# A change to a kernel

A Trainium2 kernel in raw Bass. Each change is traced through the code before it is run; then its result is given, and at the end why.

## The inputs

From the reference program:

~~~python
D_MODEL = 1024
BATCH = 1
SEQ = 128
DEPTH = 2
DEC_BATCH = 1
DEC_SEQ = 512
PAST_LEN = 128
GRID_W = 64
N_HEADS = 8
HEAD_K = 128
HEAD_V = 128
HK = N_HEADS * HEAD_K
HV = N_HEADS * HEAD_V
QKV_W = 2 * HK + HV
N_PROJ = QKV_W + HV + 4 * N_HEADS
CONV_K = 5
CHUNK = 64
POOL_WINDOWS = (2, 4, 8, 16)
N_POOL_GROUPS = 4
GC = D_MODEL // N_POOL_GROUPS
D_FF = 2816
N_EXPERTS = 8
TOP_K = 2
D_FF_E = 1408
N_DN = (DEPTH + 1) // 2
N_POOL = DEPTH // 2
N_DENSE = (DEPTH + 1) // 2
N_MOE = DEPTH // 2
ALPHA = (2.0 * DEPTH) ** 0.25
BETA_INIT = (8.0 * DEPTH) ** -0.25
EPS = 1e-6
kernel_name = 'hybrid_deltanet_pool_dit_step'
_drawn_inputs = setup_inputs
def setup_inputs(seed: int = 0) -> dict:
    key = jax.random.key(seed)
    ks = jax.random.split(key, 32)
    f32 = jnp.float32
    def nrm(k, shape, s):
        return jax.random.normal(k, shape, f32) * s
    dt = jnp.exp(jax.random.uniform(ks[12], (N_DN, 2, N_HEADS), f32, math.log(1e-3), math.log(1e-1)))
    return {
        'x_prompt': nrm(ks[0], (BATCH, SEQ, D_MODEL), 1.0),
        'x_sample': nrm(ks[1], (DEC_BATCH, DEC_SEQ, D_MODEL), 1.0),
        'state_dn': nrm(ks[2], (DEC_BATCH, N_DN, 2, N_HEADS, HEAD_K, HEAD_V), 0.1),
        'c': nrm(ks[3], (DEC_BATCH, D_MODEL), 1.0),
        'c_ctx': nrm(ks[4], (D_MODEL,), 1.0),
        'ada_w': nrm(ks[5], (DEPTH, D_MODEL, 6 * D_MODEL), 0.5 * D_MODEL ** -0.5),
        'ada_b': nrm(ks[6], (DEPTH, 6 * D_MODEL), 0.02),
        'ln_g': 1.0 + nrm(ks[7], (DEPTH, 2, D_MODEL), 0.02),
        'ln_b': nrm(ks[8], (DEPTH, 2, D_MODEL), 0.02),
        'dn_w_in': nrm(ks[9], (N_DN, D_MODEL, N_PROJ), D_MODEL ** -0.5),
        'dn_conv': nrm(ks[10], (N_DN, CONV_K, QKV_W), CONV_K ** -0.5),
        'dn_a_log': jnp.log(jax.random.uniform(ks[11], (N_DN, 2, N_HEADS), f32, 1.0, 16.0)),
        'dn_dt_bias': dt + jnp.log(-jnp.expm1(-dt)),
        'dn_norm_g': 1.0 + nrm(ks[13], (N_DN, HEAD_V), 0.02),
        'dn_w_out': nrm(ks[14], (N_DN, HV, D_MODEL), HV ** -0.5 * BETA_INIT),
        'pool_w': nrm(ks[15], (N_POOL, N_POOL_GROUPS, GC, GC), GC ** -0.5 * BETA_INIT),
        'pool_b': nrm(ks[16], (N_POOL, D_MODEL), 0.02),
        'pool_scale': 1.0 + nrm(ks[17], (N_POOL, D_MODEL), 0.02),
        'ffn_w_gu': nrm(ks[18], (N_DENSE, D_MODEL, 2 * D_FF), D_MODEL ** -0.5),
        'ffn_w_down': nrm(ks[19], (N_DENSE, D_FF, D_MODEL), D_FF ** -0.5 * BETA_INIT),
        'moe_router': nrm(ks[20], (N_MOE, D_MODEL, N_EXPERTS), D_MODEL ** -0.5),
        'moe_w_gu': nrm(ks[21], (N_MOE, N_EXPERTS, D_MODEL, 2 * D_FF_E), D_MODEL ** -0.5),
        'moe_w_down': nrm(ks[22], (N_MOE, N_EXPERTS, D_FF_E, D_MODEL), D_FF_E ** -0.5 * BETA_INIT),
    }
def setup_inputs(seed=0):
    import zlib
    import numpy as np
    out = dict(_drawn_inputs(seed))
    spreads = {}
    factors = {'state_dn': 8.0, 'dn_norm_g': 8.0, 'pool_b': 8.0, 'pool_scale': 8.0}
    for name, (base, spread) in spreads.items():
        noise = np.random.default_rng([zlib.crc32(name.encode()), seed]).standard_normal(out[name].shape)
        drawn = base * np.exp(spread * noise) if base else spread * noise
        out[name] = __import__('jax').numpy.asarray(drawn.astype(out[name].dtype))
    for name, factor in factors.items():
        out[name] = (out[name] * factor).astype(out[name].dtype)
    return out
~~~

## The kernel

This version passes the check below. Parts that the changes do not touch are left out, as marked.

~~~python
from contextlib import ExitStack
import numpy as np
import concourse.bass as bass
from concourse import mybir
F32 = mybir.dt.float32
F32R = mybir.dt.float32r
I32 = mybir.dt.int32
U32 = mybir.dt.uint32
ALU = mybir.AluOpType
ACT = mybir.ActivationFunctionType
AX = mybir.AxisListType
P = 128
D = 1024
KD = D // P
T = 5
NT = T * P
H = 8
# ... lines 18 to 20 left out
WINDOWS = (2, 4, 8, 16)
ALPHA = (2.0 * 2) ** 0.25
EPS = 1e-6
RING = 3
# ... lines 25 to 32 left out
ORDER = (1, 0, 2, 3)
PROJ = (5, 7)
UNITS = 8
# ... lines 36 to 39 left out
IDENT, LT, ONES = range(3)
POOL = 3
N_CONST = POOL + 2 * len(WINDOWS)
LE, GE, GT = range(N_CONST, N_CONST + 3)
LEVEL = GT + 1
HB = P // 2
IDC = LEVEL + LEVELS - 1
N_ALL = IDC + 1
def shape_constants():
# ... lines 49 to 65 left out
    for kind, seg in enumerate((P, GRID_W)):
        for g, w in enumerate(WINDOWS):
            for t in range(P):
                base = t // seg * seg
                lo, hi = max(t - w // 2, base), min(t - w // 2 + w, base + seg)
# ... lines 71 to 73 left out
class Ring:
    def __init__(self):
        self.base = 0
    def slot(self, k):
        return (self.base + k) % RING
    def loaded(self, k, i=0, per=0):
        return 32 * ((self.base + k) // RING + 1) + i * (32 * (per // RING))
# ... lines 81 to 95 left out
def backbone(nc, A, out_prompt, out_sample, out_state, mod_dram, xs_dram, ys_dram, xpark, combo_dram):
    with ExitStack() as ctx:
        def sb(name, shape, dt=F32):
            return ctx.enter_context(nc.sbuf_tensor(name, shape, dt))
        def sem(name):
            return ctx.enter_context(nc.semaphore(name))
        ctx_all = ctx
        ctx = ExitStack()
# ... lines 104 to 108 left out
        ctx = ctx_all
        cm = sb("cm", [P, N_CONST, P])
        x = sb("x", [P, T, D])
        ctx = ExitStack()
        wring_lo = sb("wring_lo", [P, RING, 4, 512], F32R)
        ctx.close()
# ... lines 115 to 121 stand in the diff
        wab = sb("wab", [P, KD, 32])
        rw = sb("rw", [P, KD, 8])
        dtb = sb("dtb", [P, 16])
        alog = sb("alog", [P, 16])
        ngcol = sb("ngcol", [P, 1])
        gates5 = sb("gates5", [P, 12, T, 16])
        ss = sb("ss", [P, 8, T])
        mhalf = sb("mhalf", [P, T])
        lnst = sb("lnst", [P, T, 2, 6])
        lnmv = sb("lnmv", [P, T, 2])
        rstd = sb("rstd", [P, 2, T])
        ln0_raw = sb("ln0_raw", [P, 6, KD])
        ln0_combo = sb("ln0_combo", [P, 4, KD])
        ctx = ExitStack()
        late_mod = sb("late_mod", [P, 2, 512])
        ctx.close()
        ctx = ctx_all
        rt = sb("rt", [P, 12, T, 8])
        before = sb("before", [P, 3, T, 12])
        cnt = sb("cnt", [P, 4, 24])
# ... lines 142 to 146 left out
        zeros = sb("zeros", [P, 256])
        ctx = ExitStack()
        cmd = sb("cmd", [P, N_ALL - N_CONST, P])
# ... lines 150 to 152 left out
        xh = sb("xh", [P, KD, NT], F32R)
        xl = sb("xl", [P, KD, NT], F32R)
        cv = sb("cv", [P, 4, 644])
        big = sb("big", [P, H * NT + 2 * NT])
# ... lines 157 to 162 stand in the diff
        sb("below_span_low", [P, 3864])
        span_low = sb("span_low", [P, 2, NT], F32R)
# ... lines 165 to 167 left out
        ctx = ExitStack()
# ... lines 169 to 177 left out
        ctx = ExitStack()
# ... lines 179 to 183 left out
        ctx = ExitStack()
# ... lines 185 to 202 left out
        ctx = ExitStack()
# ... lines 204 to 213 left out
        ctx = ctx_all
        xs_stage = x
        def carve(buf, off, n, **dims):
            ap = buf[:, off:off + n]
            if not dims:
                return ap
# ... lines 220 to 225 stand in the diff
        offd = carve(spare, 0, 2 * NC, d=2, t=NC)
        vt = carve(spare, 640, 2 * NC, d=2, t=NC)
        inv = carve(spare, 1280, 2 * NC, d=2, t=NC)
# ... lines 229 to 237 left out
        xT = carve(scratch, 1944, KD * NT, k=KD, t=NT)
# ... lines 239 to 260 left out
        def mod_acc(g):
            return oT[:, MOD_HOME[g], 0:512] if g < 4 else late_mod[:, g - 4, :]
# ... lines 263 to 266 left out
        def chunk_hi(q):
            return odd_chunk_hi if q % 2 else even_chunk_hi
        def chunk_of(buf, q):
            return buf[:, (KD + q) % RING, 0:2, :].rearrange("p a (b n) -> p (a b) n", n=P)
# ... lines 271 to 274 left out
        PP = [ctx.enter_context(nc.psum_tensor(f"pp{i}", [P, 1024], F32)) for i in range(4)]
        def bank(i):
            return PP[i // 2][:, 512 * (i % 2):512 * (i % 2) + 512]
        names = """consts_in x_in small_in once_ps cond_ready ada_ps ada_sb bias_in mod_out mod_zero
# ... lines 279 to 282 left out
            s_upd sp_ready state_in state_out sqo_done sso_done rno_step og_step ogT_ps oT_ready res_ps res_step
            ln_step ln_rstd poolT_ps poolT_sb pool_ps route_step route_act final_out pool_const
# ... lines 285 to 291 stand in the diff
        F = [{n: sem(f"{n}{l}") for n in ("gu_ps", "sil_done", "h_done", "hT_ps", "hTh_ready", "hTl_ready",
                                          "down_ps", "half_done", "y_copied", "y_out", "xs_in", "xsT_ps",
                                          "xTh_ready", "xTl_ready") if l or n not in ("xs_in", "y_out")} for l in range(2)]
        slot_split = [sem(f"slot_split_{half}") for half in ("first", "second")]
# ... lines 296 to 304 left out
        ident = cm[:, IDENT, :]
# ... lines 306 to 316 left out
        AB0, SPA, SPB, G_, BETA, EG, EK, EL, EKB, TMP, MINUS_EG, T2 = range(12)
        LB, G_LOW = AB0, T2
# ... lines 319 to 341 left out
        def _(sp):
            ring = Ring()
# ... lines 344 to 349 stand in the diff
                if n:
                    return [(dst[:, 0:n, :], src[:, 0:n, :]), (dst[:, n:2 * n, :], src[:, n:2 * n, :])]
                return [(dst[:, :, 0:w], src[:, :, 0:w]), (dst[:, :, w:2 * w], src[:, :, w:2 * w])]
            def fill(k, parts, i=0, per=0, l=None):
                if l is None:
                    sp.wait_ge(S["slot_free"], ring.freed(k, i, per))
                if l == 0 and i == 0 and k < RING:
                    sp.wait_ge(S["slot_free"], ring.freed(k))
                elif l and isinstance(i, int) and i == 0 and 0 < k < RING:
                    sp.wait_ge(S["slot_free"], 2 * (ring_of[0].base + k) + 2 * RING)
                for half, pieces in enumerate(parts(ring.slot(k))):
                    if l is not None:
# ... lines 362 to 384 stand in the diff
                    dst = chunk_of(wring, q)
                    return [quarters(dst[:, 4 * a:4 * a + 4, :], A["dn_w_in"][hd + KD * c][:, 4 * a:4 * a + 4, :])
                            for a in range(2)]
                fill(q, parts)
            def ada_loads(lo, hi):
                for i in range(lo, hi):
                    layer, c0 = MOD_GROUPS[1 + i // 16]
                    k, half = i // 2 % KD, i % 2
                    if i >= RING:
                        sp.wait_ge(S["ada_ps"], 1 + (i - RING) // 2 + 1)
                    sp.dma_start(ada_buf(i), A["ada_w"][layer][k * P:(k + 1) * P, c0 + 1024 * half:c0 + 1024 * half + 1024]
                                 .rearrange("p (b n) -> p b n", b=2)).then_inc(ada_in[i % RING], 16)
            out_ring = Ring()
            out_ring.base = KD + CHUNKS * H
            def out_load(k, half, n, h):
                s = out_ring.slot(k)
                for dst, src in quarters(wring[:, s, 2 * half:2 * half + 2, :],
                                         A["dn_w_out"][0].rearrange("(k p) n -> p k n", p=P)[:, h:h + 2, 512 * n:512 * n + 512]):
                    sp.dma_start(dst, src).then_inc(slot_loaded[s][half], 16)
            def out_skip(k, half):
# ... lines 405 to 412 stand in the diff
            for hd in range(H):
                for b, ahead in enumerate((2, 3, None, 4, 5)):
                    i = 2 * (BURSTS * hd + b) + RING
# ... lines 416 to 419 left out
                    elif ahead and q < CHUNKS * H + RING:
                        k = q - CHUNKS * H
                        sp.wait_ge(S["slot_free"], 2 * (KD + CHUNKS * H + k + 1))
                        out_load(k, 0, 0, 2 * k)
            sp.wait_ge(S["ada_ps"], 1 + BURSTS * H)
# ... lines 425 to 445 left out
            def expert_fill(l, e, k, gu_w, down_w):
                if k < 12:
                    j, a = k // 2, k % 2
                    w = 512 if j < 5 else 256
                    def parts(s):
                        src = [gu_w[4 * j + 2 * a + b] if j < 5 else gu_w[20 + a][:, 512 * b:512 * b + 512] for b in range(2)]
# ... lines 452 to 533 left out
            for k in range(2):
                for split in slot_split:
                    sp.wait_ge(split, k + 1 + 18 * 8 + 36)
                for half in slot_loaded[ring.slot(k)]:
                    sp.sem_inc(half, 32)
# ... lines 539 to 547 left out
        def _(pe):
            ring = Ring()
            pe.sem_inc(S["slot_free"], 2 * RING)
            def slot(k, i=0, per=0):
                for half in slot_loaded[ring.slot(k)]:
# ... lines 553 to 597 stand in the diff
                return slice(HB * t, HB * t + HB)
# ... lines 599 to 602 left out
            def project(h, lo, hi):
                for i in range(lo, hi):
                    pos, k = i // UNITS, i % UNITS
                    b0, b1 = proj_banks(h, pos)
                    q = CHUNKS * h + pos
                    if k == 0:
                        if pos == 0:
                            pe.wait_ge(S["chunk_low_pool"], h + 1)
                        else:
                            pe.wait_ge(S["chunk_low_dve"], 3 * h + pos)
                        if pos == 0 and h:
                            pe.wait_ge(S["ex_ready"], 2 * h)
# ... lines 615 to 621 stand in the diff
                                           start=(k == 0 and n == 0), stop=(k == KD - 1 and n == 2))
                            if k == 0 and (pos or h == 1) and n == 0 and side == 0:
                                mm.then_inc(S["slot_free"], 2)
                    if k == KD - 1:
                        mm.then_inc(S["q_k_v_ps"], 1)
            def mod_burst(b):
                k, out = b % KD, bank(1 + 2 * (b % 2))
                for i in (2 * b, 2 * b + 1):
                    pe.wait_ge(ada_in[i % RING], 16 * (i // RING + 1))
                if b >= 2:
                    pe.wait_ge(S["ada_sb"], b)
# ... lines 633 to 865 left out
            def scan(h):
# ... lines 867 to 911 left out
                solve(h, 4)
# ... lines 913 to 920 stand in the diff
            for kind, (mf, mb) in enumerate(((LE, GE), (GT, LT), (ONES, ONES))):
                pe.matmul(cum[:, kind, :, 0:8], cmat(mf), gf, start=True, stop=True)
                mm = pe.matmul(cum[:, kind, :, 8:16], cmat(mb), gb, start=True, stop=True)
            mm.then_inc(S["once_ps"], 1)
# ... lines 925 to 962 left out
            pe.sem_inc(S["slot_free"], 4)
# ... lines 964 to 975 left out
            pe.sem_inc(S["slot_free"], 4)
# ... lines 977 to 1175 left out
            pe.sem_inc(S["slot_free"], 4)
# ... lines 1177 to 1211 left out
        def _(pool):
# ... lines 1213 to 1264 left out
            def k_decayed(h, d):
# ... lines 1266 to 1268 left out
                elif d == 0:
                    pool.wait_ge(S["gate_step"], 12)
                pool.tensor_tensor(per_tile(kdec(d)), per_tile(kn), col_bc(gcol(EKB, d, h)), ALU.mult)\
# ... lines 1272 to 1278 stand in the diff
            gate_masks(0)
            k_scale(0)
            chunk_low(CHUNKS)
# ... lines 1282 to 1377 left out
        def _(act):
            act.sem_inc(S["oT_ready"], 1)
            act.sem_inc(S["state_out"], 1)
            for l in range(2):
                for n in ("hTh_ready", "xTh_ready", "y_copied"):
                    act.sem_inc(F[l][n], 1)
            act.sem_inc(F[1]["y_out"], 1)
            act.wait_ge(S["once_ps"], 1)
            act.wait_ge(S["mod_zero"], 2)
            act.activation(cs[:, :, 0:2], PP[3][:, 0:16].rearrange("p (r k) -> p k r", r=2), ACT.Silu)\
                .then_inc(S["cond_ready"], 1)
            def load_bias(g):
                layer, c0 = MOD_GROUPS[g]
                for r in range(2):
                    act.dma_start(mod_rows(g, r), A["ada_b"][layer][c0:c0 + 2048].rearrange("(j n) -> j n", n=512))\
                        .then_inc(S["bias_in"], 16)
            def store_mod(g):
                layer, c0 = MOD_GROUPS[g]
                act.wait_ge(S["ada_sb"], 1 + last_burst(g))
                for r in range(2):
# ... lines 1398 to 1440 stand in the diff
                    act.wait_ge(S["conv_step"], 15 * (h - 1) + 5 * (pos + 1))
                else:
                    act.wait_ge(S["pool_const"], 2)
# ... lines 1444 to 1447 left out
                act.activation(cbuf[:, c, 6 + HALF:6 + NT], bank(b1)[:, 0:HALF], ACT.Copy).then_inc(S["conv_in"], 1)
            def z_silu(h, side):
# ... lines 1450 to 1455 left out
                src = bank(3) if h else bank(side)
# ... lines 1457 to 1547 left out
            def scan(h):
# ... lines 1549 to 1588 left out
                if h + 2 < H:
                    chunk_high(CHUNKS * (h + 2) + 1)
# ... lines 1591 to 1601 stand in the diff
            k_squares(0)
            conv_silu(0, 1)
            act.wait_ge(S["gate_step"], 11)
# ... lines 1605 to 1763 left out
            for t in range(T):
# ... lines 1765 to 1767 left out
                act.activation(pT[:, t % 2, :], PP[t % 2][:, :], ACT.Copy).then_inc(S["poolT_sb"], 1)
            def first_high(k, s):
                act.wait_ge(slot_loaded[ring_of[1].slot(k)][s], ring_of[1].loaded(k))
# ... lines 1771 to 1774 left out
            for t in range(T):
                if t == 3:
                    first_high(1, 0)
                    first_high(1, 1)
# ... lines 1779 to 1789 stand in the diff
            ffn(1)
# ... lines 1791 to 1796 left out
            for t in range(T):
                for i in range(2):
                    act.activation(gate_diag[:, t, i, :], ident, ACT.Copy, scale=gates2[:, i, t:t + 1]).then_inc(S["end_act"], 1)
            for t in range(T):
                square_sum(t)
        @block.vector
# ... lines 1803 to 1855 stand in the diff
            bc16 = lambda a: a.rearrange("p (o h) -> p o h", o=1).to_broadcast([P, T, 16])
            gstep(dve.tensor_tensor(gates5[:, T2, :, :], abv[:, :, 0:16], bc16(dtb[:, :]), ALU.add))
            gstep(dve.scalar_tensor_tensor(gates5[:, SPA, :, :], gates5[:, T2, :, :], -1.0, gates5[:, T2, :, :], ALU.mult, ALU.max))
            dve.wait_ge(S["gate_act"], 4)
# ... lines 1860 to 1866 left out
            dve.wait_ge(S["gate_act"], 5)
            gstep(dve.tensor_scalar(gates5[:, LB, :, :], gates5[:, LB, :, :], -1.0, None, ALU.mult))
            def conv(h, pos, lo, hi):
                c = ORDER[pos]
                a = cv_of(c, h)
                for j in range(lo, hi):
                    wcol = convw[:, j, h + 8 * c:h + 8 * c + 1]
                    if j == 0:
# ... lines 1875 to 1880 left out
                        ins = dve.tensor_scalar(a, cbuf[:, c, 0:644], wcol, None, ALU.mult)
                    else:
                        dve.wait_ge(S["conv_step"], 15 * h + (5 * pos + j))
                        ins = dve.scalar_tensor_tensor(a, cbuf[:, c, j:j + 644], wcol, a, ALU.mult, ALU.add)
# ... lines 1885 to 2024 left out
            def scan(h):
# ... lines 2026 to 2097 left out
                if nx:
                    a_blocks(h + 1, 1)
# ... lines 2100 to 2108 stand in the diff
            dve.wait_ge(S["gate_act"], 6)
            gstep(dve.tensor_tensor(gates5[:, EKB, :, :], gates5[:, BETA, :, :], gates5[:, EK, :, :], ALU.mult))
            gstep(dve.tensor_scalar(gates5[:, MINUS_EG, :, :], gates5[:, EG, :, :], -1.0, None, ALU.mult))
# ... lines 2112 to 2119 left out
            res_n = [0]
            def rstep(ins):
# ... lines 2122 to 2128 stand in the diff
                dve.wait_ge(S["res_ps"], T * n + t + 1)
                v = rstep(dve.tensor_tensor(tmp, bank(out_bank(n, t)), g1_rows[1 if t else 0][:, cols], ALU.mult))
# ... lines 2131 to 2133 left out
                dve.bn_stats(lnst[:, t, n, :], x[:, t, cols]).then_inc(S["ln_step"], 1)
            def h_row(t):
# ... lines 2136 to 2141 left out
                dve.scalar_tensor_tensor(h, x[:, t, :], lnmv[:, t, 0:1], sc2[:, r, :], ALU.subtract, ALU.mult).then_inc(S["h_tiles"], 1)
# ... lines 2143 to 2151 left out
            def add_y(e, a, t):
                b = t if a == 0 or t > 1 else 5 + t
                i = (2 * e + a) * T + t
                cols = slice(512 * a, 512 * a + 512)
# ... lines 2156 to 2328 left out
                dve.scalar_tensor_tensor(xt, xt, lnmv[:, t, 0:1], ag_row, ALU.subtract, ALU.mult).then_inc(S["x2_step"], 1)
                dve.wait_ge(S["x2_step"], 2 * t + 1)
                dve.wait_ge(S["pool_ps"], t + 1)
                dve.scalar_tensor_tensor(xt, xt, rstd[:, 1, t:t + 1], PP[2 + t % 2][:, :], ALU.mult, ALU.add).then_inc(S["x2_step"], 1)
# ... lines 2333 to 2362 left out
            def rts(ins):
                step[0] += 1
                ins.then_inc(S["route_step"], 1)
# ... lines 2366 to 2368 left out
            c8 = lambda a: a.to_broadcast([P, T, 8])
            w8 = slice(4, 12)
            for k in range(2):
# ... lines 2372 to 2378 stand in the diff
            rts(dve.tensor_tensor(rt[:, E_, :, :], lg, c8(rt[:, SUM, :, 0:1]), ALU.subtract))
            dve.wait_ge(S["route_act"], 1)
# ... lines 2381 to 2384 left out
            dve.wait_ge(S["pool_const"], 4)
# ... lines 2386 to 2402 left out
            rts(dve.tensor_tensor(rt[:, SEL, :, :], rt[:, TOP, :, :], rt[:, SECOND, :, :], ALU.add))
            rsync()
# ... lines 2405 to 2411 stand in the diff
            over = flat[:, 320:360].rearrange("p (e i) -> p e i", e=8)
# ... lines 2413 to 2463 left out
                dve.scalar_tensor_tensor(xt, xt, lnmv[:, t, 0:1], norm_row(0), ALU.subtract, ALU.mult).then_inc(S["x2_step"], 1)
                dve.wait_ge(S["x2_step"], 2 * T + 2 * t + 1)
                dve.scalar_tensor_tensor(xt, xt, rstd[:, 1, t:t + 1], norm_row(1), ALU.mult, ALU.add).then_inc(S["x2_step"], 1)
# ... lines 2467 to 2496 left out
_INS = ["x_prompt", "x_sample", "state_dn", "c", "c_ctx", "ada_w", "ada_b", "ln_g", "ln_b", "dn_w_in", "dn_conv",
        "dn_a_log", "dn_dt_bias", "dn_norm_g", "dn_w_out", "pool_w", "pool_b", "pool_scale", "ffn_w_gu",
        "ffn_w_down", "moe_router", "moe_w_gu", "moe_w_down"]
def kernel(**inputs):
    import numpy as _np
    import concourse.bacc as _bacc
    from concourse.bass_utils import run_bass_kernel_spmd as _run
# ... lines 2504 to 2516 stand in the diff
    A["consts"] = nc.dram_tensor("in_consts", arrays["in_consts"].shape, F32, kind="ExternalInput").ap()
    outs = [nc.dram_tensor(n, s, F32, kind="ExternalOutput").ap()
            for n, s in (("y_prompt", (1, P, D)), ("y_sample", (1, 4 * P, D)), ("new_state", (1, 1, 2, H, P, P)))]
    scratch = [nc.dram_tensor(n, s, F32, kind="Internal").ap()
# ... lines 2521 to 2525 left out
~~~

## The check

Each version is built for the chip and then run in the instruction-level simulator with its race detector on. The run must end, and the outputs must be finite and agree with the reference within bounds. A version can fail by a data race, a semaphore race, a deadlock, NaN or inf, wrong values, a read of memory that it has not written, or a refusal by the build. The simulator fills memory that was never written with NaN and refuses most reads of bytes that still belong to an earlier tile.

## Change 1, to the kernel above

~~~diff
--- before.py
+++ after.py
@@ -115,7 +115,7 @@
         ctx = ctx_all
         wring = sb("wring", [P, RING, 4, 512])
         modcol = sb("modcol", [P, 2, 2, KD])
-        condr = sb("condr", [16, P])
+        condr = sb("condr", [32, P])
         cs = sb("cs", [P, KD, 32])
         convr = sb("convr", [120, P])
         convw = sb("convw", [P, 5, 24])
@@ -157,6 +157,10 @@
         scratch = sb("scratch", [P, 15388])
         strict_mask = sb("strict_mask", [P, 2, P], F32R)
         g_high = sb("g_high", [P, T, 16], F32R)
+        ctx.close()
+        ctx = ExitStack()
+        sb("below_first_low", [P, (N_ALL - N_CONST) * P + 6 * P + 2 * KD * NT + 4 * 644])
+        first_low = sb("first_low", [P, KD, P], F32R)
         ctx.close()
         ctx = ExitStack()
         sb("below_scratch", [P, (N_ALL - N_CONST) * P + 6 * P + 2 * KD * NT + 4 * 644 + H * NT + 2 * NT])
@@ -220,6 +224,10 @@
             names = " ".join(dims)
             return ap.rearrange(f"p ({names}) -> p {names}", **dims)
         oT = carve(big, 0, H * NT, h=H, t=NT)
+        first_chunk = carve(big, 0, KD * P, k=KD, c=P)
+        first_rows_sb = carve(big, 2 * NT, 512, i=2, c=256)
+        pick_rows = rstd[:, 0, 0:2]
+        first_bias = lnst.rearrange("p t a b -> p (t a b)")[:, 0:2 * KD].rearrange("p (w k) -> p w k", w=2)
         kn, rhs = carve(big, H * NT, NT), carve(big, H * NT + NT, 2 * P, d=2, t=P)
         NC = T * HB
         spare = x[:, :, :].rearrange("p t d -> p (t d)")
@@ -285,7 +293,7 @@
             xt_upper xs_zero slot_hi hrow_ready xs_scattered x_parked x_back hcol_ps hcol_ready tbl_ready y_in
             end_rows end_act end_res end_out g1_in ln0_rows_in g2_in ln0_in h_tiles
             ln0_x ffn_res ksum raw_in combo_step mid_rows_in gs_in pool_bias_in h2_rows_in
-            a2_in pw_scaled x2_step """.split()
+            a2_in pw_scaled x2_step first_ps first_sb """.split()
         S = {n: sem(n) for n in names}
         slot_loaded = [[sem(f"slot_loaded{i}_{half}") for half in ("first", "second")] for i in range(RING)]
         ada_in = [sem(f"ada_in{i}") for i in range(RING)]
@@ -344,6 +352,7 @@
             sp.dma_start(cm[:, 0:POOL, :], A["consts"][:, 0:POOL, :]).then_inc(S["consts_in"], 16)
             sp.dma_start(condr[0:8, :], A["c_ctx"].rearrange("(k p) -> k p", p=P)).then_inc(S["small_in"], 16)
             sp.dma_start(condr[8:16, :], A["c"][0].rearrange("(k p) -> k p", p=P)).then_inc(S["small_in"], 16)
+            sp.dma_start(condr[16:32, :], A["ada_b"][0][0:2 * D].rearrange("(k p) -> k p", p=P)).then_inc(S["small_in"], 16)
             sp.dma_start(convr[:, :], A["dn_conv"][0].rearrange("j (c p) -> (j c) p", p=P)).then_inc(S["small_in"], 16)
             def quarters(dst, src):
                 n, w = dst.shape[1] // 2, dst.shape[2] // 2
@@ -362,23 +371,18 @@
                         sp.wait_ge(slot_split[half], k + 1 + i * per + 36 * l)
                     for dst, src in pieces:
                         sp.dma_start(dst, src).then_inc(slot_loaded[ring.slot(k)][half], 16)
-            def rows2048(k):
+            def first_columns(k):
                 def parts(s):
-                    return [quarters(wring[:, s, 2 * a:2 * a + 2, :],
-                                     A["ada_w"][0][k * P:(k + 1) * P, 1024 * a:1024 * a + 1024].rearrange("p (b n) -> p b n", b=2))
-                            for a in range(2)]
+                    src = A["ada_first"][k].rearrange("p (a n) -> p a n", a=4)
+                    return [quarters(wring[:, s, 2 * a:2 * a + 2, :], src[:, 2 * a:2 * a + 2, :]) for a in range(2)]
                 return parts
             sp.dma_start(x[:, 0, :], A["x_prompt"][0]).then_inc(S["x_in"], 16)
             sp.dma_start(x[:, 1:T, :], A["x_sample"][0].rearrange("(t p) d -> p t d", p=P)).then_inc(S["x_in"], 16)
+            sp.dma_start(first_chunk, A["dn_w_in"][KD * ORDER[0]]).then_inc(S["x_in"], 16)
+            sp.dma_start(wab[:, :, :], A["dn_w_ab"]).then_inc(S["x_in"], 16)
             for k in range(KD):
-                fill(k, rows2048(k))
+                fill(k, first_columns(k))
             ring.base += KD
-            sp.dma_start(cmd[:, :, :], A["consts"][:, N_CONST:, :]).then_inc(S["consts_in"], 16)
-            sp.dma_start(wab[:, :, :], A["dn_w_ab"]).then_inc(S["small_in"], 16)
-            sp.dma_start(rw[:, :, :], A["moe_router"][0].rearrange("(k p) n -> p k n", p=P)).then_inc(S["small_in"], 16)
-            sp.dma_start(dtb[:, :], A["dn_dt_bias"][0].rearrange("d h -> (d h)").partition_broadcast(P)).then_inc(S["small_in"], 16)
-            sp.dma_start(alog[:, :], A["dn_a_log"][0].rearrange("d h -> (d h)").partition_broadcast(P)).then_inc(S["small_in"], 16)
-            sp.dma_start(ngcol[:, :], A["dn_norm_g"][0].rearrange("(p o) -> p o", o=1)).then_inc(S["small_in"], 16)
             def chunk_fill(q):
                 hd, c = q // CHUNKS, ORDER[q % CHUNKS]
                 def parts(s):
@@ -405,8 +409,13 @@
                 s = out_ring.slot(k)
                 sp.wait_ge(slot_loaded[s][half], out_ring.loaded(k - RING))
                 sp.sem_inc(slot_loaded[s][half], 32)
-            for q in range(RING):
-                chunk_fill(q)
+            chunk_fill(1)
+            sp.dma_start(cmd[:, :, :], A["consts"][:, N_CONST:, :]).then_inc(S["consts_in"], 16)
+            sp.dma_start(rw[:, :, :], A["moe_router"][0].rearrange("(k p) n -> p k n", p=P)).then_inc(S["small_in"], 16)
+            sp.dma_start(dtb[:, :], A["dn_dt_bias"][0].rearrange("d h -> (d h)").partition_broadcast(P)).then_inc(S["small_in"], 16)
+            sp.dma_start(alog[:, :], A["dn_a_log"][0].rearrange("d h -> (d h)").partition_broadcast(P)).then_inc(S["small_in"], 16)
+            sp.dma_start(ngcol[:, :], A["dn_norm_g"][0].rearrange("(p o) -> p o", o=1)).then_inc(S["small_in"], 16)
+            chunk_fill(2)
             ada_loads(0, RING)
             for q in range(RING, 2 + CHUNKS):
                 chunk_fill(q)
@@ -553,45 +562,49 @@
                     pe.wait_ge(half, ring.loaded(k, i, per))
                 return ring.slot(k)
             pe.wait_ge(S["consts_in"], 16)
-            pe.wait_ge(S["small_in"], 48)
-            pe.transpose(PP[3][:, 0:16], condr[:, :], ident[0:16, 0:16]).then_inc(S["once_ps"], 1)
+            pe.wait_ge(S["small_in"], 64)
+            pe.transpose(PP[3][:, 0:32], condr[:, :], ident[0:32, 0:32]).then_inc(S["once_ps"], 1)
             pe.transpose(PP[3][:, 512:632], convr[:, :], ident[0:120, 0:120]).then_inc(S["once_ps"], 1)
-            def transpose_x(lo, hi):
-                for t in range(lo, hi):
-                    if t >= 4:
-                        pe.wait_ge(S["xt_ready"], t - 3)
-                        pe.wait_ge(S["xt_upper"], t - 3)
-                    for k in range(KD):
-                        mm = pe.transpose(PP[t % 4][:, k * P:(k + 1) * P], x[:, t, k * P:(k + 1) * P], ident)
-                    mm.then_inc(S["xt_ps"], 1)
-            pe.wait_ge(S["x_in"], 32)
-            transpose_x(0, 3)
-            pe.wait_ge(S["cond_ready"], 1)
-            for k in range(KD):
-                s = slot(k)
-                for j in range(4):
-                    mm = pe.matmul(bank(6)[32 * j:32 * j + 32, :], cs[:, k, :], wring[:, s, j, :],
-                                   start=(k == 0), stop=(k == KD - 1))
-                mm.then_inc(S["slot_free" if k < KD - 1 else "ada_ps"], 2 if k < KD - 1 else 1)
-            pe.wait_ge(S["ada_ps"], 1)
-            pe.sem_inc(S["slot_free"], 2)
-            ring.base += KD
-            pe.wait_ge(S["mod_zero"], 1)
-            pe.wait_ge(S["ada_sb"], 1)
-            for c in range(4):
-                mm = pe.transpose(bank(7)[:, c * P:(c + 1) * P], mod_acc(0)[:, c * P:(c + 1) * P], ident)
-            mm.then_inc(S["once_ps"], 1)
-            pe.wait_ge(S["modcol_ready"], 1)
-            transpose_x(3, T)
-            pe.wait_ge(S["consts_in"], 32)
-            pe.wait_ge(S["small_in"], 16 * 8)
+            pe.wait_ge(S["x_in"], 64)
             for t in range(T):
-                pe.wait_ge(S["xt_ready"], max(t + 1, 2))
-                pe.wait_ge(S["xt_upper"], max(t + 1, 2))
+                if t >= 2:
+                    pe.wait_ge(S["xt_ready"], t - 1)
+                    pe.wait_ge(S["xt_upper"], t - 1)
                 for k in range(KD):
+                    mm = pe.transpose(PP[t % 2][:, k * P:(k + 1) * P], x[:, t, k * P:(k + 1) * P], ident)
+                mm.then_inc(S["xt_ps"], 1)
+            def first_strips(c):
+                w = wring[:, ring.slot(c), :, :].rearrange("p a (b n) -> p (a b) n", n=256)
+                if c >= 2:
+                    pe.wait_ge(S["first_sb"], c - 1)
+                elif c:
+                    pe.wait_ge(S["xt_ready"], T)
+                    pe.wait_ge(S["xt_upper"], T)
+                for i in range(2):
+                    pe.wait_ge(slot_loaded[ring.slot(c)][i], ring.loaded(c))
+                    for j in range(4):
+                        mm = pe.matmul(bank(4 * (1 - c % 2))[32 * j:32 * j + 32, 0:256], cs[:, 4 * i + j, :],
+                                       w[:, 4 * i + j, :], start=(i == 0), stop=(i == 1))
+                mm.then_inc(S["first_ps"], 1)
+            def first_columns(c):
+                pe.wait_ge(S["first_sb"], c + 1)
+                pe.sem_inc(S["slot_free"], 2)
+                for w in range(2):
+                    mm = pe.matmul(bank(6)[:, 64 + 4 * c + 2 * w:66 + 4 * c + 2 * w], first_rows_sb[:, c % 2, w * P:(w + 1) * P],
+                                   pick_rows, start=True, stop=True)
+                mm.then_inc(S["once_ps"], 1)
+            def gate_columns(k):
+                if k == 0:
+                    pe.wait_ge(S["xt_ready"], T)
+                    pe.wait_ge(S["xt_upper"], T)
+                    pe.wait_ge(S["pool_const"], 3)
+                    pe.matmul(bank(2)[:, 0:32 * T], ident, zeros[:, 0:32 * T], start=True, stop=False)
+                pe.wait_ge(S["xt_upper"], T + k + 1)
+                for t in range(T):
                     mm = pe.matmul(bank(2)[:, 32 * t:32 * t + 32], xT[:, k, t * P:(t + 1) * P], wab[:, k, :],
-                                   start=(k == 0), stop=(k == KD - 1))
-            mm.then_inc(S["once_ps"], 2)
+                                   start=False, stop=(k == KD - 1 and t == T - 1))
+                if k == KD - 1:
+                    mm.then_inc(S["once_ps"], 1)
             def tiles(j):
                 return slice(j * P, (j + 1) * P)
             def blk(t):
@@ -615,7 +628,9 @@
                             pe.wait_ge(S["v_ready"], h)
                         elif pos:
                             pe.wait_ge(S["conv_in"], 3 * h + pos)
-                    hi, lo = chunk_hi(q)[:, k, :], chunk_of(wring_lo, q)[:, k, :]
+                    if q == 0:
+                        pe.wait_ge(S["xl_ready"], k + 1)
+                    hi, lo = chunk_hi(q)[:, k, :], chunk_of(wring_lo, q)[:, k, :] if q else first_low[:, k, :]
                     for n, (w, xs) in enumerate(((hi, xh), (hi, xl), (lo, xh))):
                         for side, b in enumerate((b0, b1)):
                             mm = pe.matmul(bank(b)[:, 0:HALF], w, xs[:, k, HALF * side:HALF * (side + 1)],
@@ -913,8 +928,25 @@
                 early(11, 12)
                 z_side(h + 1, 1, 6, 8)
                 adds(h, 4)
-            pe.wait_ge(S["xl_ready"], T)
-            project(0, 0, 3 * UNITS)
+            pe.wait_ge(S["cond_ready"], 1)
+            pe.wait_ge(S["mod_zero"], 3)
+            for c in range(KD):
+                first_strips(c)
+                if c == 5:
+                    for half in slot_loaded[ring.slot(c)]:
+                        pe.sem_inc(half, 32)
+                if c >= 2:
+                    project(0, c - 2, c - 1)
+                first_columns(c)
+                if c == KD - 1:
+                    pe.sem_inc(S["ada_ps"], 1)
+                if c >= 2:
+                    gate_columns(c - 2)
+            ring.base += KD
+            for k in range(KD - 2, KD):
+                project(0, k, k + 1)
+                gate_columns(k)
+            project(0, UNITS, 3 * UNITS)
             pe.wait_ge(S["gate_step"], 6)
             gf, gb = gates5[:, G_, :, 0:8], gates5[:, G_, :, 8:16]
             cum = bank(6)[:, 0:240].rearrange("p (s t h) -> p s t h", s=3, h=16)
@@ -1272,7 +1304,8 @@
                     .then_inc(S["kdec_ready"], 1)
             def chunk_low(q):
                 pool.wait_ge(S["chunk_high"], q + 1)
-                pool.tensor_tensor(chunk_of(wring_lo, q), chunk_of(wring, q), chunk_hi(q)[:, :, :].bitcast(F32), ALU.subtract)\
+                low, whole = (chunk_of(wring_lo, q), chunk_of(wring, q)) if q else (first_low[:, :, :], first_chunk)
+                pool.tensor_tensor(low, whole, chunk_hi(q)[:, :, :].bitcast(F32), ALU.subtract)\
                     .then_inc(S["chunk_low_pool"], 1)
             chunk_low(0)
             pool.wait_ge(S["gate_step"], 10)
@@ -1398,43 +1431,37 @@
                     act.dma_start(mod_dram[layer, r, c0:c0 + 2048].rearrange("(j n) -> j n", n=512), mod_rows(g, r))\
                         .then_inc(S["mod_out"], 16)
             act.wait_ge(S["mod_zero"], 3)
-            for g in range(6):
+            for g in range(1, 6):
                 load_bias(g)
-            def x_high(t):
-                act.wait_ge(S["xt_ready"], t + 1)
-                act.wait_ge(S["xt_upper"], t + 1)
-                act.activation(xh[:, :, t * P:(t + 1) * P], xT[:, :, t * P:(t + 1) * P], ACT.Copy).then_inc(S["xh_ready"], 1)
             def chunk_high(q):
                 s, n = (KD + q) % RING, (KD + q) // RING + 1
-                for half in slot_loaded[s]:
-                    act.wait_ge(half, 32 * n)
+                if q:
+                    for half in slot_loaded[s]:
+                        act.wait_ge(half, 32 * n)
+                else:
+                    act.wait_ge(S["x_in"], 64)
                 if q >= 2:
                     act.wait_ge(S["slot_free"], 2 * RING + 2 * (KD + q - 1))
-                act.activation(chunk_hi(q)[:, :, :], chunk_of(wring, q), ACT.Copy).then_inc(S["chunk_high"], 1)
-            act.wait_ge(S["modcol_ready"], 1)
+                act.activation(chunk_hi(q)[:, :, :], chunk_of(wring, q) if q else first_chunk, ACT.Copy).then_inc(S["chunk_high"], 1)
             for t in range(T):
-                r = 1 if t else 0
                 act.wait_ge(S["xt_ps"], t + 1)
-                for k in range(KD // 2, KD):
-                    ins = act.activation(xT[:, k, t * P:(t + 1) * P], PP[t % 4][:, k * P:(k + 1) * P], ACT.Identity,
+                act.activation(xT[:, KD // 2:KD, t * P:(t + 1) * P], PP[t % 2][:, 512:1024].rearrange("p (k t) -> p k t", t=P),
+                               ACT.Copy).then_inc(S["xt_upper"], 1)
+            chunk_high(0)
+            act.wait_ge(S["xt_ready"], T)
+            act.wait_ge(S["xt_upper"], T)
+            for k in range(KD):
+                act.wait_ge(S["modcol_ready"], k + 1)
+                for r, cols in enumerate((slice(0, P), slice(P, NT))):
+                    ins = act.activation(xT[:, k, cols], xT[:, k, cols], ACT.Identity,
                                          scale=modcol[:, 1, r, k:k + 1], bias=modcol[:, 0, r, k:k + 1])
                 ins.then_inc(S["xt_upper"], 1)
-                if t:
-                    x_high(t - 1)
-            x_high(T - 1)
-            chunk_high(0)
+                act.wait_ge(S["xt_upper"], T + k + 1)
+                act.activation(xh[:, k, :], xT[:, k, :], ACT.Copy).then_inc(S["xh_ready"], 1)
             chunk_high(1)
             act.wait_ge(S["consts_in"], 32)
             for i, m in enumerate((LT, GT)):
                 act.activation(strict_mask[:, i, :], cmat(m), ACT.Copy)
-            act.wait_ge(S["gate_step"], 3)
-            act.activation(gates5[:, SPA, :, :], gates5[:, SPA, :, :], ACT.Exp, scale=-1.0).then_inc(S["gate_act"], 1)
-            act.activation(gates5[:, TMP, :, :], gates5[:, AB0, :, :], ACT.Exp, scale=-1.0).then_inc(S["gate_act"], 1)
-            act.activation(alog[:, :], alog[:, :], ACT.Exp).then_inc(S["gate_act"], 1)
-            act.wait_ge(S["gate_act"], 1)
-            act.activation(gates5[:, SPB, :, :], gates5[:, SPA, :, :], ACT.Ln, bias=1.0).then_inc(S["gate_act"], 1)
-            act.wait_ge(S["gate_step"], 7)
-            act.activation(gates5[:, LB, :, :], gates5[:, TMP, :, :], ACT.Ln).then_inc(S["gate_act"], 1)
             def conv_input(h, pos):
                 act.wait_ge(S["q_k_v_ps"], CHUNKS * h + pos + 1)
                 if h:
@@ -1591,11 +1618,19 @@
                 out_square(h)
             conv_input(0, 0)
             chunk_high(2)
+            act.wait_ge(S["gate_step"], 3)
+            act.activation(gates5[:, SPA, :, :], gates5[:, SPA, :, :], ACT.Exp, scale=-1.0).then_inc(S["gate_act"], 1)
+            act.activation(gates5[:, TMP, :, :], gates5[:, AB0, :, :], ACT.Exp, scale=-1.0).then_inc(S["gate_act"], 1)
+            act.activation(alog[:, :], alog[:, :], ACT.Exp).then_inc(S["gate_act"], 1)
+            act.wait_ge(S["gate_act"], 1)
+            act.activation(gates5[:, SPB, :, :], gates5[:, SPA, :, :], ACT.Ln, bias=1.0).then_inc(S["gate_act"], 1)
+            act.wait_ge(S["gate_step"], 7)
+            act.activation(gates5[:, LB, :, :], gates5[:, TMP, :, :], ACT.Ln).then_inc(S["gate_act"], 1)
             conv_input(0, 1)
             chunk_high(3)
             conv_silu(0, 0)
             conv_input(0, 2)
-            act.wait_ge(S["once_ps"], 6)
+            act.wait_ge(S["once_ps"], 12)
             cum = bank(6)[:, 0:240].rearrange("p (s q) -> p s q", s=3)
             act.activation(gates5[:, EG:EG + 3, :, :].rearrange("p s t h -> p s (t h)"), cum, ACT.Exp)\
                 .then_inc(S["gate_act"], 1)
@@ -1779,11 +1814,11 @@
                 act.wait_ge(S["hcol_ps"], t + 1)
                 act.activation(hcol[:, :, t * P:(t + 1) * P], PP[t % 2][:, :].rearrange("p (k t) -> p k t", k=KD), ACT.Copy)\
                     .then_inc(S["hcol_ready"], 1)
-            act.wait_ge(S["once_ps"], 6 + T - 1)
+            act.wait_ge(S["once_ps"], 12 + T - 1)
             act.activation(lgT[:, 0:512], PP[3][0:8, 0:512], ACT.Copy).then_inc(S["hcol_ready"], 1)
             act.wait_ge(S["hcol_ps"], T + 1)
             act.activation(iota, bank(4)[:, 0:P], ACT.Copy).then_inc(S["hcol_ready"], 1)
-            act.wait_ge(S["once_ps"], 6 + T)
+            act.wait_ge(S["once_ps"], 12 + T)
             act.activation(lgT[:, 512:NT], PP[3][0:8, 512:NT], ACT.Copy).then_inc(S["hcol_ready"], 1)
             act.wait_ge(S["route_step"], 2)
             act.activation(rt[:, 0, :, :], rt[:, 0, :, :], ACT.Exp).then_inc(S["route_act"], 1)
@@ -1803,53 +1838,53 @@
         def _(dve):
             dve.wait_ge(S["once_ps"], 2)
             dve.tensor_copy(convw[:, :, :].rearrange("p j c -> p (j c)"), PP[3][:, 512:632]).then_inc(S["mod_zero"], 1)
+            dve.memset(cs[:, :, :], 0.0).then_inc(S["mod_zero"], 1)
+            dve.wait_ge(S["cond_ready"], 1)
+            for w in range(2):
+                dve.tensor_scalar(first_bias[:, w, :], PP[3][:, 16 + KD * w:16 + KD * w + KD], float(w), None, ALU.add)
+            dve.tensor_reduce(pick_rows, ident.rearrange("p (s r) -> p r s", s=4)[:, 0:2, :], AX.X, ALU.add)
+            dve.memset(late_mod[:, :, :], 0.0)
+            dve.memset(oT[:, 5:8, 0:512], 0.0).then_inc(S["mod_zero"], 1)
             dve.memset(xinv[:, :, :, :], 0.0)
-            dve.memset(cs[:, :, :], 0.0).then_inc(S["mod_zero"], 1)
-            dve.memset(late_mod[:, :, :], 0.0)
-            dve.memset(oT[:, 3:8, 0:512], 0.0).then_inc(S["mod_zero"], 1)
             for l in range(2):
                 for n in ("hTl_ready", "xTl_ready"):
                     dve.sem_inc(F[l][n], 1)
             dve.sem_inc(slot_split[0], RING)
             def add_mod(b, out):
                 dve.wait_ge(S["ada_ps"], b + 1)
-                g = 0 if b == 0 else 1 + (b - 1) // KD
-                dve.wait_ge(S["bias_in"], 32 * 6)
-                if b:
-                    dve.wait_ge(S["ada_sb"], b)
+                g = 1 + (b - 1) // KD
+                dve.wait_ge(S["bias_in"], 32 * 5)
+                dve.wait_ge(S["ada_sb"], b)
                 dve.tensor_tensor(mod_acc(g), mod_acc(g), out, ALU.add).then_inc(S["ada_sb"], 1)
+            for t in range(T):
+                dve.wait_ge(S["xt_ps"], t + 1)
+                dve.tensor_copy(xT[:, 0:KD // 2, t * P:(t + 1) * P], PP[t % 2][:, 0:512].rearrange("p (k t) -> p k t", t=P))\
+                    .then_inc(S["xt_ready"], 1)
             dve.wait_ge(S["mod_zero"], 3)
-            add_mod(0, bank(6))
-            dve.wait_ge(S["once_ps"], 3)
-            mc = bank(7).rearrange("p (c j q) -> p q j c", c=4, q=32)
-            for w in range(2):
-                for r in range(2):
-                    ins = dve.tensor_scalar(modcol[:, w, r, :].rearrange("p (j c) -> p j c", j=2), mc[:, r, 2 * w:2 * w + 2, :],
-                                            float(w), None, ALU.add)
-            ins.then_inc(S["modcol_ready"], 1)
-            dve.wait_ge(S["modcol_ready"], 1)
-            for t in range(T):
-                r = 1 if t else 0
-                dve.wait_ge(S["xt_ps"], t + 1)
-                for k in range(KD // 2):
-                    last = dve.tensor_scalar(xT[:, k, t * P:(t + 1) * P], PP[t % 4][:, k * P:(k + 1) * P],
-                                             modcol[:, 1, r, k:k + 1], modcol[:, 0, r, k:k + 1], ALU.mult, ALU.add)
-                last.then_inc(S["xt_ready"], 1)
+            dve.sem_inc(S["ada_sb"], 1)
+            def x_low(k):
+                dve.wait_ge(S["xh_ready"], k + 1)
+                dve.tensor_tensor(xl[:, k, :], xT[:, k, :], xh[:, k, :].bitcast(F32), ALU.subtract).then_inc(S["xl_ready"], 1)
+            for c in range(KD):
+                dve.wait_ge(S["first_ps"], c + 1)
+                dve.tensor_copy(first_rows_sb[:, c % 2, :], bank(4 * (1 - c % 2))[:, 0:256]).then_inc(S["first_sb"], 1)
+                dve.wait_ge(S["once_ps"], 2 + c + 1)
+                dve.tensor_tensor(modcol[:, :, :, c], bank(6)[:, 64 + 4 * c:68 + 4 * c].rearrange("p (w r) -> p w r", w=2),
+                                  first_bias[:, :, c:c + 1].to_broadcast([P, 2, 2]), ALU.add).then_inc(S["modcol_ready"], 1)
+                if c:
+                    x_low(c - 1)
+            x_low(KD - 1)
             def chunk_low(q):
                 dve.wait_ge(S["chunk_high"], q + 1)
                 dve.tensor_tensor(chunk_of(wring_lo, q), chunk_of(wring, q), chunk_hi(q)[:, :, :].bitcast(F32), ALU.subtract)\
                     .then_inc(S["chunk_low_dve"], 1)
-            for t in range(T):
-                cols = slice(t * P, (t + 1) * P)
-                dve.wait_ge(S["xh_ready"], t + 1)
-                dve.tensor_tensor(xl[:, :, cols], xT[:, :, cols], xh[:, :, cols].bitcast(F32), ALU.subtract).then_inc(S["xl_ready"], 1)
             chunk_low(1)
             step = [0]
             def gstep(ins):
                 step[0] += 1
                 ins.then_inc(S["gate_step"], 1)
                 dve.wait_ge(S["gate_step"], step[0])
-            dve.wait_ge(S["once_ps"], 5)
+            dve.wait_ge(S["once_ps"], 11)
             abv = bank(2)[:, 0:160].rearrange("p (t w) -> p t w", t=T)
             gstep(dve.tensor_copy(gates5[:, AB0, :, :], abv[:, :, 16:32]))
             dve.wait_ge(S["small_in"], 16 * 8)
@@ -2100,9 +2135,10 @@
                 right_sides(4)
                 outputs(4)
                 assert done[0] == 18
+            chunk_low(2)
             for part in range(2):
                 conv(0, part, 0, 5)
-                chunk_low(part + 2)
+            chunk_low(3)
             k_sums(0)
             k_normal(0)
             conv(0, 2, 0, 5)
@@ -2122,7 +2158,7 @@
                 res_n[0] += 1
                 ins.then_inc(S["res_step"], 1)
                 return res_n[0]
-            dve.wait_ge(S["x_in"], 64)
+            dve.wait_ge(S["x_in"], 96)
             def residual0(n, t):
                 cols = slice(512 * n, 512 * n + 512)
                 tmp = res1 if t % 2 else res0
@@ -2372,7 +2408,7 @@
                 dve.wait_ge(S["slot_hi"], hi_count(1, 2 * k))
                 dve.tensor_tensor(wlo[:, 2 * k, :, :], wring[:, ring_of[1].slot(k), 0:2, :],
                                   whi[:, 2 * k, :, :].bitcast(F32), ALU.subtract).then_inc(slot_split[0], 1)
-            dve.wait_ge(S["once_ps"], 7 + T)
+            dve.wait_ge(S["once_ps"], 13 + T)
             lg = bank(5)[:, 0:40].rearrange("p (t e) -> p t e", t=T)
             rts(dve.tensor_reduce(rt[:, SUM, :, 0:1], lg, AX.X, ALU.max))
             rsync()
@@ -2405,7 +2441,7 @@
             assert step[0] <= ROUTE_SEL, step[0]
             dve.sem_inc(S["route_step"], ROUTE_SEL - step[0])
             step[0] = ROUTE_SEL
-            dve.wait_ge(S["once_ps"], 8 + T)
+            dve.wait_ge(S["once_ps"], 14 + T)
             dve.wait_ge(S["pool_const"], 4)
             rank = bank(5)[:, 0:40].rearrange("p (t e) -> p t e", t=T)
             upto = tiles_before[:, 2, 4:4 + T, :]
@@ -2504,13 +2540,14 @@
     nc = _bacc.Bacc("TRN2", target_bir_lowering=False, num_devices=1)
     arrays, A = {}, {}
     laid = {name: _np.asarray(inputs[name]) for name in _INS}
+    laid["ada_first"] = laid["ada_w"][0][:, 0:2 * D].reshape(KD, P, 2, KD, P).transpose(3, 1, 0, 2, 4).reshape(KD, P, 2 * D)
     w_in = laid["dn_w_in"][0].reshape(KD, P, -1)
     laid["dn_w_in"] = w_in[:, :, 0:4 * D].reshape(KD, P, 4 * KD, P).transpose(2, 1, 0, 3)
     laid["dn_w_ab"] = w_in[:, :, 4 * D:].transpose(1, 0, 2)
     ffn_gu = laid["ffn_w_gu"][0].reshape(D, 2, 2, FE).transpose(2, 0, 1, 3)
     laid["ffn_w_gu"], laid["ffn_w_down"] = by_slots(ffn_gu, laid["ffn_w_down"][0].reshape(2, FE, D))
     laid["moe_w_gu"], laid["moe_w_down"] = by_slots(laid["moe_w_gu"][0], laid["moe_w_down"][0])
-    for name in _INS + ["dn_w_ab"]:
+    for name in _INS + ["dn_w_ab", "ada_first"]:
         arrays[f"in_{name}"] = _np.ascontiguousarray(laid[name])
         A[name] = nc.dram_tensor(f"in_{name}", arrays[f"in_{name}"].shape, F32, kind="ExternalInput").ap()
     arrays["in_consts"] = shape_constants()
~~~

### Trace

1. The hunks, in order.
- `condr` grows to [32, P]. `first_low` overlays `big`; `first_chunk` and `first_rows_sb` are carved from `big`, `pick_rows` from `rstd`, `first_bias` from `lnst`. Semaphores `first_ps` and `first_sb` are new.
- SP: an `ada_b` load on `small_in`. `ada_first` column blocks replace `rows2048`. `first_chunk` and `wab` load on `x_in`. Chunk 0 is no longer filled; `cmd` and the small loads move after `chunk_fill(1)`.
- PE: x transposes in PP[0..1], strips in banks 4 and 0, columns in bank 6, gates in bank 2, interleaved with `project(0, ...)`.
- Pool, ACT and DVE: chunk 0 comes from `big`; modulation runs per k in place in `xT`; gate activations move; `chunk_low(2)` moves. `once_ps` constants rise by 6 and the second `x_in` wait rises to 96.
- Host: `ada_first` is laid out.

2. Overlay. `below_first_low` is the `below_scratch` sum less `H * NT + 2 * NT`, which is the size of `big`, so `first_low` starts at `big` column 0. It holds 1024 columns, the bytes of `first_chunk`. Pool subtracts in place, just as `wring_lo` and `wring` already share bytes. `first_rows_sb` is columns 1280 to 1791, disjoint. The DVE memset now covers heads 5 to 7, columns 3200 on. Nothing overlaps there.

3. That memset formerly began at head 3. Do groups 1 to 3 still start zeroed? `MOD_HOME` is left out. Group 0 no longer accumulates, so three homes for three groups is consistent, but the values cannot be read here. `load_bias` now issues 5 groups × 2 × 16 = 160, matching `32 * 5`.

4. Host layout. The reshape gives (k, p, w, c, n) and the transpose (c, p, k, w, n): block c holds eight 256-wide pieces by k. `w[:, 4 * i + j, :]` is piece k = 4i+j, and half i of the slot holds pieces 4i to 4i+3, the half waited on. Each strip quadrant j gets start at i=0 and stop at i=1. The Trainium skill's PSUM page makes the cleared region bank × quadrant, so four strips in one bank do not disturb one another.

5. `pick_rows[p, r]` sums `ident[p, 32s + r]` over s, so it is 1 where p mod 32 = r. The column matmul therefore sums the four strips for r = 0, 1. Its columns 64 to 95 of bank 6 give (w, r) per c. `first_bias[w, c]` comes from transposed `condr` rows 16+8w+c, with 1 added for w=1. This agrees with modcol 0 as bias and 1 as scale. `first_bias` and `pick_rows` precede the memset that raises `mod_zero` to 3, which PE and DVE both wait for.

6. Ring counts. Slot 2 carries k=2 (32) and k=5 (64); PE adds 32 at c=5 after waiting for 64, giving 96 in place of item 8. Item 11 makes 128, and `chunk_high(3)` asks 32·(11//3+1) = 128. Slot 0 takes 0, 3, 6, 9, giving 128 for chunk 1; slot 1 takes 1, 4, 7, 10, giving 128 for chunk 2. Can item 11's DMA increments mix with PE's? Reuse after item 8 needs `slot_free` from the pos 1 matmul, later on PE, so they are ordered. `slot_free` still gets 6 + 16 = 22 before that matmul makes 24, as `chunk_high(2)` requires.

7. Strip hand-off. c=0 uses bank 4, untouched by the transposes. c=1 uses bank 0 after `xt_ready` and `xt_upper` reach T. c=2 reuses bank 4 after `first_sb` 1; c=7 reuses bank 0 after `first_sb` 6, the copy of c=5. `first_rows_sb[0]` is overwritten at c=2 after DVE waited `once_ps` 3, when column 0 had finished. PE writes bank 6 for c+1 only after `first_sb` c+2, issued after DVE's bank 6 read of c; the Trainium skill's PSUM page calls that queue strict FIFO. No collision appears.

8. Does the interleave lock? At c=2 PE has issued strips 2, then `project(0, 0, 1)` waits `xl_ready` 1. DVE gives that at its iteration 1, after modcol 1, which needs only columns 1, already issued. ACT needs `modcol_ready` 1 for xh 0. A middle trip, c=5, waits `xl_ready` 4 from iteration 4; then `gate_columns(3)` waits `xt_upper` 9 = T+4, from ACT k=3. The tail k=7 needs `x_low(7)`, after the DVE loop. Every wait points backward.

9. Transposes: for t=2 PE waits both ready counts at 1 before rewriting PP[0]. DVE reads the low bank and ACT the high bank of a pair, so they are in different banks. In-place modulation follows `xt_ready` T and `xt_upper` T; xh waits T+k+1. `x_low` waits `xh_ready`.

10. Gates. A zero matmul over 160 columns with start sets the bits, and the rest accumulate with start False. That replaces several open start groups in one bank, which would have cleared each other. `zeros` is read after `pool_const` 3; Pool's increments are left out, so which one covers `zeros` is unseen. `once_ps` counts 2 + 8 + 1 = 11, then 12 with cum, matching 11, 12, 13+T, 14+T.

11. Removed PE waits. `consts_in` 32 went: does cum read `cmd` unordered? Cum waits `gate_step` 6; DVE passes step 3 only after `gate_act` 4; ACT's gate work follows its own `act.wait_ge(S["consts_in"], 32)`. That chain closes it. `wab` is covered by `x_in` 64. `small_in` totals 4 + 4 loads = 128, and the first 64 cannot mix with later ones, since SP issues those only after PE frees slots.

12. ACT and DVE ordering later. ACT does conv_input(0,0), `chunk_high(2)` (needs pos 1 started, which needs conv_in 1 and `chunk_low(1)`), then gates. DVE finishes gates, does `chunk_low(2)`, then conv 0 and 1. ACT's `chunk_high(3)` needs 26 from pos 2, which needs `chunk_low(2)`, now ahead of the convs. `chunk_low(3)` then follows. No cycle appears.

13. Earlier `chunk_high(0)`: its destination's home is unseen, but all x transposes are done by `xt_ps` 5, so even x as home would be safe. `q_k_v_ps` orders chunk 0's reads before later oT use. The `x_in` total is 64 + 32 = 96 for the reload. `ada_ps` and `ada_sb` each still receive their one standing increment.

14. Weighing: no fault follows from printed lines. The riskiest access is PE reading `cmd` for cum without its own wait, closed by ACT's `consts_in` wait through `gate_act` and `gate_step`. Residual doubt lies in `MOD_HOME`, `pool_const` 3 and the unseen projection banks. The forecast is that it passes.

Verdict before the run: it passes the check (chance of passing: 77 in 100).

### Result

The version passed the check. It also gave the right result on a Trainium2 chip.

## Why change 1 passed

A near version failed with a data race:

~~~text
RaceCondition: Single-core race (core 0)
WRITE(late_mod) without proper synchronization with prior op WRITE(cnt) which is DVE instruction #3, but this WRITE is only synchronized with DVE instructions through #0.
Prior Instruction I-19864 : DVE TensorScalarPtr out=[dt.float32@cnt_set+24:[[96, 128], [1, 8]]] in=[dt.float32@pp3_set+16:[[1024, 128], [1, 8]], 0] op0=AluOpType.add reverse0=False op1=AluOpType.bypass reverse1=False apply_transpose=False is_tensor_scalar_addr=False is_scalar_tensor_tensor=False is_tensor_tensor_scan=False negate_second_output=False 
Current Instruction I-19867 : DVE Memset out=[dt.float32@late_mod_set:[[1024, 128], [1, 1024]]] mode=Const constant=0 
~~~

From that version to this one (the hunks that bear on the fault; 4 others are left out):

~~~diff
--- before.py
+++ after.py
@@ -227,5 +227,6 @@
         first_chunk = carve(big, 0, KD * P, k=KD, c=P)
         first_rows_sb = carve(big, 2 * NT, 512, i=2, c=256)
-        pick_rows, first_bias = cnt[:, 0, 0:2], cnt[:, 1, 0:16].rearrange("p (w k) -> p w k", w=2)
+        pick_rows = rstd[:, 0, 0:2]
+        first_bias = lnst.rearrange("p t a b -> p (t a b)")[:, 0:2 * KD].rearrange("p (w k) -> p w k", w=2)
         kn, rhs = carve(big, H * NT, NT), carve(big, H * NT + NT, 2 * P, d=2, t=P)
         NC = T * HB
~~~

The easy place to break was where the new small temporaries live. `late_mod` is declared in a stack closed at once, then `rt`, `before` and `cnt` are declared. Laid end to end from the same start they take 480 + 180 + 96 = 756 words, inside `late_mod`'s 1024, so `cnt` would sit at about words 660 to 755 of it; padding is not printed.

The near version kept `pick_rows` and `first_bias` in `cnt`. Its message names the pair: I-19864 writes `cnt_set+24` from `pp3_set+16`, which is `first_bias` for w=0, and I-19867 is `dve.memset(late_mod[:, :, :], 0.0)`. Both are on DVE with no wait between. The message supplies the ordering rule; the Trainium skill's VectorE page likewise says the DRAIN does not make a same-engine read-after-write safe. Even in order, that memset would zero both temporaries before use (not run).

This version has `pick_rows = rstd[:, 0, 0:2]` and `first_bias` in the first 16 of `lnst`'s 60 words. Both tensors are declared before `late_mod` and still held, so the memset cannot reach them. Readers are ordered: the memset of `oT[:, 5:8, 0:512]` after them raises `mod_zero` to 3, and PE and DVE wait for 3.

The trace in hindsight. Step 5 came nearest: it saw that `first_bias` and `pick_rows` "precede the memset that raises `mod_zero` to 3", but never asked whether the `late_mod` memset between covers their bytes. Step 2 checked overlap only inside `big`, and step 14 named `cmd` as the riskiest access, so the real risk stayed open.

Step 10 is false in "replaces several open start groups in one bank": the removed loop had `for t` outside `for k`, so each group finished before the next started. Step 12 is false in "DVE finishes gates" before `chunk_low(2)`: the `gstep` calls for `EKB` and `MINUS_EG`, behind `dve.wait_ge(S["gate_act"], 6)`, come after the convs.

Steps 3, 10 and 13 left `MOD_HOME`, `pool_const` 3 and the home of `chunk_hi` open on left-out lines, and step 14 added the projection banks. The pass and the correct chip run show no fault there in this version.

To carry over. When a change parks temporaries in an existing buffer, work out from the declaration order and closed stacks which other tensor shares those bytes, and look for a write to that tensor, a memset included, between the temporary's write and its last read.
